# A change to a kernel

A Trainium2 kernel in Tile. Each change is traced through the code before it is run; then its result is given, and at the end why.

## The inputs

From the reference program:

~~~python
D_MODEL = 1024
BATCH = 1
SEQ = 512
DEPTH = 2
PLE_DIM = 256
N_A_LAYERS = DEPTH // 2
N_B_LAYERS = DEPTH - N_A_LAYERS
GDN_HEADS = 8
GDN_HEAD_DIM = 128
GDN_WIDTH = GDN_HEADS * GDN_HEAD_DIM
CONV_WIDTH = 4
GDN_CHUNK = 64
SB_HEADS = 8
SB_HEAD_DIM = 128
SB_WIDTH = SB_HEADS * SB_HEAD_DIM
SB_BLOCK = 128
FFN_HIDDEN = -(-8 * D_MODEL // (3 * 256)) * 256
EPS = 1e-6
DEPTH_2 = 1
D_FF = 2816
RMS_EPS = 1e-6
N_DIR = 2
D_HYENA = 512
HYENA_ORDER = 2
HYENA_BANDS = 16
HYENA_EMB = 2 * HYENA_BANDS + 1
HYENA_FFN = 64
HYENA_MIN_DECAY = abs(math.log(1e-2)) / 1.5
HYENA_MAX_DECAY = abs(math.log(1e-2)) / 0.3
FILTER_EPS = 1e-6
D_RWKV = 512
RWKV_HEAD = 64
RWKV_HEADS = D_RWKV // RWKV_HEAD
DECAY_LORA = 64
AAA_LORA = 64
GATE_LORA = 160
GN_EPS = 64e-5
N_HY_IN = 3 * D_HYENA
N_RW_IN = 3 * D_RWKV + N_DIR * (DECAY_LORA + AAA_LORA) + GATE_LORA
N_GATE = 2 * D_MODEL
N_IN = N_HY_IN + N_RW_IN + N_GATE
_drawn_inputs = setup_inputs
def setup_inputs(seed=0):
    out = dict(first_inputs(seed))
    for name, value in second_inputs(seed + 1).items():
        if name != "x":
            out[name + "_2"] = value
    return out
def setup_inputs(seed=0):
    import zlib
    import numpy as np
    out = dict(_drawn_inputs(seed))
    spreads = {}
    factors = {'ln_ffn': 2.996,
     'ln_ple': 33.27,
     'gdn_norm': 3.526,
     'kv_norm': 4.689,
     'k_norm': 8.0,
     'sb_q_norm': 8.0,
     'ffn1_norm_2': 3.922,
     'rw_w2_2': 5.85,
     'rw_a0_2': 3.274,
     'rw_k_k_2': 175.245,
     'rw_k_a_2': 21.95,
     'rw_ln_w_2': 39.335,
     'rw_ln_b_2': 64.0,
     'ffn2_norm_2': 5.167,
     'hy_conv_b_2': 26.103,
     'hy_ffn_b1_2': 3.421,
     'hy_ffn_b2_2': 2.826,
     'hy_sin_freq_2': 5.809,
     'hy_ffn_b3_2': 3.948,
     'hy_decay_2': 4.111}
    for name, (base, spread) in spreads.items():
        noise = np.random.default_rng([zlib.crc32(name.encode()), seed]).standard_normal(out[name].shape)
        drawn = base * np.exp(spread * noise) if base else spread * noise
        out[name] = __import__('jax').numpy.asarray(drawn.astype(out[name].dtype))
    for name, factor in factors.items():
        out[name] = (out[name] * factor).astype(out[name].dtype)
    return out
~~~

## The kernel

This version passes the check below. Parts that the changes do not touch are left out, as marked.

~~~python
import heapq
import math
from contextlib import ExitStack, contextmanager
import numpy as np
import concourse.bass as bass
import concourse.tile as tile
from concourse import mybir
F32 = mybir.dt.float32
F32R = mybir.dt.float32r
AF = mybir.ActivationFunctionType
ALU = mybir.AluOpType
AX = mybir.AxisListType
PSUM = bass.MemoryType.PSUM
T = 512
D = 1024
KT = D // 128
HID = 2816
HT = HID // 128
EPS = 1e-6
TWO_PI = (6.28125, 0.0019350051879882812, 3.019916050561733e-07)
PI_LO = 3.1415925
def _view_shape(shape, pat, kw):
# ... lines 23 to 53 left out
class View:
    def __init__(self, base, ops, shape, dtype):
        self.base, self.ops, self.shape, self.dtype = base, ops, tuple(shape), dtype
    def _v(self, op, shape, dtype=None):
        return View(self.base, self.ops + (op,), shape, dtype or self.dtype)
    def __getitem__(self, key):
        shape = np.broadcast_to(np.int8(0), self.shape)[key].shape
        return self._v(lambda a: a[key], shape)
    def rearrange(self, pat, **kw):
        return self._v(lambda a: a.rearrange(pat, **kw), _view_shape(self.shape, pat, kw))
    def bitcast(self, dt):
        return self._v(lambda a: a.bitcast(dt), self.shape, dt)
    def to_broadcast(self, shape):
        return self._v(lambda a: a.to_broadcast(list(shape)), shape)
    def real(self):
        a = self.base.place()
        for op in self.ops:
            a = op(a)
        return a
class Tile(View):
    def __init__(self, pool, shape, dtype, name):
        View.__init__(self, self, (), shape, dtype)
        self.pool, self.name = pool, name
        self.lastw, self.readers, self.uses = None, [], 0
        self.left, self.slot, self.until, self.at, self.last = 0, None, 0.0, None, None
    def place(self):
        if self.at is None:
            p = self.pool
            self.at = p.real.tile([128, p.cols], self.dtype, tag=f"{p.name}{self.slot}", name=f"{p.name}{self.slot}")
# ... lines 83 to 92 left out
class Pool:
    def __init__(self, name, n, cols, space=None, reserve=0, fifo=False):
        self.name, self.n, self.cols, self.space, self.reserve, self.fifo = name, n, cols, space, reserve, fifo
        self.free = [(0.0, i) for i in range(n)]
        self.real = None
        self.order, self.head = [], 0
class Op:
    __slots__ = ("eng", "meth", "args", "kw", "prio", "cost", "deps", "users", "tiles", "new", "ndep", "ready", "func", "drains", "load", "end", "start", "idx", "turn", "cols", "kind", "ins", "flex", "slow")
ACT_SETS = {
# ... lines 102 to 106 left out
ACT_ANY = ("Copy", "Identity", "Square", "Abs", "Relu")
LAT = {"tensor": {"scalar": 197.0, "vector": 197.0, "tensor": 0.0},
# ... lines 109 to 112 left out
TICK, COLS = 10240 / 3, 3100.0
class Recorder:
    def __init__(self):
        self.ops, self.pools = [], {}
        for e in ("vector", "scalar", "gpsimd", "any", "tensor", "sync"):
            setattr(self, e, Engine(self, e))
    def pool(self, name, n, cols, **kw):
        self.pools[name] = Pool(name, n, cols, **kw)
    def tile(self, pool, shape, dtype, name):
        return Tile(self.pools[pool], shape, dtype, name)
    def add(self, eng, meth, args, kw):
# ... lines 124 to 143 left out
        op.tiles, op.new = [], []
# ... lines 145 to 166 left out
        def n(v):
            p = 1
            for s in v.shape[1:]:
                p *= s
            return p
# ... lines 172 to 213 left out
    def lane(self, a, b):
        i = len(self.ops)
        yield
        ops = self.ops[i:]
        w = [o.cost if o.eng == "tensor" else 40.0 for o in ops]
        at, step = a, (b - a) / max(sum(w), 1.0)
        for o, x in zip(ops, w):
            o.turn = at
            at += x * step
    def merge(self, i):
        for r, o in enumerate(sorted(self.ops[i:], key=lambda o: (o.turn, o.idx))):
            o.prio = i + r
    def schedule(self, near=60, switch=120, window=4000, thin=400, stay=20, spare=400.0):
        ops = self.ops
        for p in self.pools.values():
# ... lines 229 to 395 left out
    def emit(self, nc, tc, es):
        for p in self.pools.values():
            kw = {"space": p.space} if p.space is not None else {}
            p.real = es.enter_context(tc.tile_pool(name=p.name, bufs=1, **kw))
        real = lambda a: a.real() if isinstance(a, View) else a
        with tc.manual_schedule():
            for op in self.out:
                if op.load:
                    nc.scalar.preload_act_table_set(op.load)
                f = getattr(getattr(nc, op.eng), op.meth)
                op.ins = f(*[real(a) for a in op.args], **{k: real(a) for k, a in op.kw.items()})
class Engine:
    def __init__(self, rec, name):
        self._rec, self._name = rec, name
    def __getattr__(self, meth):
        return lambda *a, **kw: self._rec.add(self._name, meth, a, kw)
class K:
    def __init__(self, A):
# ... lines 414 to 426 left out
        self.vecs = nc.tile("vecs", [128, NVEC], F32, "vecs")
        nc.sync.dma_start(out=self.vecs, in_=A["vecs"])
        self.ident = self.c128("ident")
# ... lines 430 to 432 left out
        m16 = nc.tile("c1", [128, 2, 128], F32, "m16")
# ... lines 434 to 442 left out
    def c128(self, name, shape=None):
        return self.nc.tile("c128", shape or [128, 128], F32, name)
    def t(self, dt=F32, shape=None, name="t"):
        return self.nc.tile("t", shape or [128, T], dt, name)
    def q(self, shape=None, name="q"):
        return self.nc.tile("q", shape or [128, 128], F32, name)
    def bank(self):
        return self.nc.tile("m", [128, T], F32, "m")
    def sbank(self, shape=None):
        return self.nc.tile("s", shape or [128, T], F32, "s")
    def vec(self, name, i=0):
        o = VEC[name][0] + i
        return self.vecs[:, o:o + 1]
    def weight(self, ap, m=128):
        nc = self.nc
        p, n = ap.shape
        raw = nc.tile("wr", [128, 1024], F32, "wr")
        nc.sync.dma_start(out=raw[:p, :n], in_=ap)
        wh = nc.tile("wh", [128, 1024], F32R, "wh")
        nc.scalar.activation(wh[:p, :n], raw[:p, :n], AF.Copy)
        wl = nc.tile("wl", [128, 1024], F32R, "wl")
        nc.any.tensor_sub(wl[:p, :n], raw[:p, :n], wh[:p, :n].bitcast(F32))
        return wh[:p, :n].rearrange("p (k m) -> p k m", m=m), wl[:p, :n].rearrange("p (k m) -> p k m", m=m)
    def split(self, src, scale=None, src2=None):
        nc = self.nc
        hi = self.t(F32R, name="hi")
        lo = self.t(F32R, name="lo")
        if scale is None:
            nc.scalar.activation(hi, src, AF.Copy)
            nc.vector.tensor_sub(lo, src, hi.bitcast(F32))
        else:
            nc.scalar.activation(hi, src, AF.Copy, scale=scale)
            nc.vector.scalar_tensor_tensor(lo, src, scale, hi.bitcast(F32), op0=ALU.mult, op1=ALU.subtract)
        return hi, lo
    def split_h(self, gname):
        return [self.split(self.h[k], self.vec(gname, k)) for k in range(KT)]
    def mm3(self, out, xs, units):
        nc = self.nc
        blocks = [(w[0][:, j], w[1][:, j]) for w in units for j in range(w[0].shape[1])]
        n = len(blocks)
        for i, ((wh, wl), (xh, xl)) in enumerate(zip(blocks, xs)):
            p = xh.shape[0]
            nc.tensor.matmul(out, lhsT=wh, rhs=xh, start=(i == 0), stop=False)
            nc.tensor.matmul(out, lhsT=wh, rhs=xl, start=False, stop=False)
            nc.tensor.matmul(out, lhsT=wl, rhs=xh, start=False, stop=(i == n - 1))
    def rsqrt(self, x, out):
        nc = self.nc
        nc.scalar.activation(out, x, AF.Ln)
        nc.scalar.activation(out, out, AF.Exp, scale=-0.5)
        a = self.t(name="rs")
        sl = tuple([slice(0, out.shape[0])])
        a = a[:out.shape[0], :out.shape[1]] if len(out.shape) == 2 else a
        nc.vector.tensor_mul(a, out, out)
        nc.vector.scalar_tensor_tensor(a, a, -0.5, x, op0=ALU.mult, op1=ALU.mult)
        nc.vector.scalar_tensor_tensor(out, a, 1.5, out, op0=ALU.add, op1=ALU.mult)
# ... lines 498 to 507 left out
        ps = self.sbank()
        nc.tensor.matmul(ps, lhsT=self.ones, rhs=acc, start=True, stop=True)
# ... lines 510 to 544 left out
        ps = []
# ... lines 546 to 572 left out
    def bcast_rows(self, src):
        nc = self.nc
        hl = self.t(F32R, name="hl")
        nc.scalar.activation(hl, src, AF.Copy)
        for o in (0, 64):
            nc.vector.tensor_sub(hl[o + 32:o + 40], src[o:o + 8], hl[o:o + 8].bitcast(F32))
        return hl
# ... lines 580 to 593 left out
    def l2(self, src, eps, scale, out):
        nc = self.nc
        sq = self.t(name="sq")
        nc.scalar.activation(sq, src, AF.Square)
        ps = self.sbank()
        nc.tensor.matmul(ps, lhsT=self.ones, rhs=sq, start=True, stop=True)
        x = self.t(name="l2x")
        nc.vector.tensor_scalar(x, ps, eps, None, op0=ALU.add)
        y = self.t(name="l2y")
        self.rsqrt(x, y)
        nc.vector.scalar_tensor_tensor(out, src, scale, y, op0=ALU.mult, op1=ALU.mult)
    def solve_base(self, ats, neg):
        nc = self.nc
        w = ats[0].shape[2]
        nm = sum(a.shape[1] for a in ats)
        small = (lambda n: self.q([128, nm, 16], n)) if nm <= 8 else (lambda n: self.t(shape=[128, nm, 16], name=n))
        gj = 4 if nm <= 8 else 2
        ct = small("ct")
        o = 0
        for a in ats:
            n = a.shape[1]
            tmp = self.t(shape=[128, n, w], name="ctt")
            nc.any.tensor_mul(tmp, a, neg[:, None, :].to_broadcast([128, n, w]))
            nc.vector.tensor_reduce(ct[:, o:o + n, :], tmp.rearrange("p c (b s) -> p c s b", s=16), axis=AX.X, op=ALU.add)
            o += n
        nc.vector.tensor_add(ct[:, :nm], ct[:, :nm], self.dl16[:, None, :].to_broadcast([128, nm, 16]))
        xc = small("xc")
        nc.vector.tensor_copy(xc[:, :nm], self.dl16[:, None, :].to_broadcast([128, nm, 16]))
        for g in range(16 // gj - 1, -1, -1):
            pb = self.sbank([128, gj, nm, 16])
            for j in range(gj - 1, -1, -1):
                s = gj * g + j
                if s == 15:
                    continue
                nc.tensor.matmul(pb[:, j], lhsT=self.sel16[s // 4][:, s % 4], rhs=ct[:, :nm], start=True, stop=True)
            for j in range(gj - 1, -1, -1):
                s = gj * g + j
                if s == 15:
                    continue
                tmp = small("xt")
                nc.vector.tensor_mul(tmp[:, :nm, s:], xc[:, :nm, s:], pb[:, j, :, s:])
                nc.vector.tensor_reduce(xc[:, :nm, s:s + 1], tmp[:, :nm, s:], axis=AX.X, op=ALU.add)
        return xc
    def solve_x(self, xc, n):
        nc = self.nc
        x = self.t(name="X").rearrange("p (c r) -> p c r", c=4)[:, :n]
        nc.vector.tensor_mul(
            x.rearrange("p c (b s) -> p c b s", s=16),
            xc[:, :, None, :].to_broadcast([128, n, 8, 16]),
            self.bm16[:, None, :].to_broadcast([128, n, 128]).rearrange("p c (b s) -> p c b s", s=16))
        y = self.t(name="Y").rearrange("p (c r) -> p c r", c=4)[:, :n]
        py = self.sbank([128, 4, 128])
        for c in range(n):
            nc.tensor.transpose(py[:, c], x[:, c], self.ident)
        nc.scalar.activation(y, py[:, :n], AF.Copy)
        return x, y
    def gdn(self):
        nc = self.nc
        A = self.A
# ... lines 653 to 690 left out
        sc = nc.tile("c1", [128, 6, 4, 8], F32, "gsc")
# ... lines 692 to 703 left out
        for hp in range(4):
            st = []
            for hd in (2 * hp, 2 * hp + 1):
# ... lines 707 to 729 left out
                E = self.t(name="E").rearrange(c4, c=4)
# ... lines 731 to 769 left out
            for i, hd in enumerate((2 * hp, 2 * hp + 1)):
                at, qkt, qd, kbg, kdc, bv = st[i]
                X, Y = self.solve_x(xc[:, 4 * i:4 * i + 4], 4)
                for lvl in range(3):
# ... lines 774 to 778 left out
                    Q = self.t(name="Q").rearrange(c4, c=4)
# ... lines 780 to 795 left out
                S = None
                for c in range(4):
# ... lines 798 to 806 left out
                    if c < 3:
# ... lines 808 to 814 left out
                        S = S2
# ... lines 816 to 838 left out
    def head_rms(self, p, x, gain, eps, scale):
        nc = self.nc
        sq = self.t(name="sq")
        nc.scalar.activation(sq, x, AF.Square)
        ps = self.sbank()
        nc.tensor.matmul(ps, lhsT=self.ones, rhs=sq, start=True, stop=True)
        m = self.t(name="hm")
        nc.vector.tensor_scalar(m, ps, scale, eps, op0=ALU.mult, op1=ALU.add)
        y = self.t(name="hy")
        self.rsqrt(m, y)
        nc.vector.scalar_tensor_tensor(x, x, gain, y, op0=ALU.mult, op1=ALU.mult)
        return x
    def attn(self):
        nc = self.nc
        A = self.A
# ... lines 854 to 920 left out
    def range_sin(self, out, x, p):
        nc = self.nc
        n = self.t(name="rk")[:p]
        big = 12582912.0
        nc.vector.tensor_scalar(n, x, 1.0 / (2.0 * math.pi), big, op0=ALU.mult, op1=ALU.add)
        nc.vector.tensor_scalar(n, n, big, None, op0=ALU.subtract)
        for c in TWO_PI:
            nc.vector.scalar_tensor_tensor(x, n, -c, x, op0=ALU.mult, op1=ALU.add)
        nc.vector.tensor_scalar(x, x, -PI_LO, PI_LO, op0=ALU.max, op1=ALU.min)
        nc.scalar.activation(out, x, AF.Sin)
    def hy_mlp(self):
        nc = self.nc
        A = self.A
        w12 = self.t(name="w12")
        nc.sync.dma_start(out=w12[:64, :128], in_=A["hy_w12"])
        fe = self.t(name="feats")
        nc.sync.dma_start(out=fe[:33], in_=A["hy_feats"])
        x = fe[:33]
        w = w12[:33, 0:64]
        for j in range(2):
            ps = self.sbank()
            nc.tensor.matmul(ps[:64], lhsT=w, rhs=x, start=True, stop=True)
            arg = self.t(name="arg")
            nc.vector.tensor_scalar(arg[:64], ps[:64], self.vec(f"hy_b{j + 1}")[:64], self.vec("hy_freq")[:64], op0=ALU.add, op1=ALU.mult)
            s = self.t(name="sinh")
            self.range_sin(s[:64], arg[:64], 64)
            x, w = s[:64], w12[:64, 64:128]
        nc.vector.memset(s[64:65], 1.0)
        hi = self.t(F32R, name="hi")
        nc.scalar.activation(hi[:65], s[:65], AF.Copy)
        lo = self.t(F32R, name="lo")
        nc.vector.tensor_sub(lo[:65], s[:65], hi[:65].bitcast(F32))
        self.hy_h = (hi, lo)
    def hy_filter(self, o):
        nc = self.nc
        A = self.A
# ... lines 957 to 959 left out
        for d in range(2):
# ... lines 961 to 966 left out
            for i in range(4):
                ts = slice(128 * i, 128 * i + 128)
                ps = self.bank()
                nc.tensor.matmul(ps, lhsT=hh[:65, ts], rhs=wh, start=True, stop=False)
                nc.tensor.matmul(ps, lhsT=hl[:65, ts], rhs=wh, start=False, stop=False)
                nc.tensor.matmul(ps, lhsT=hh[:65, ts], rhs=wl, start=False, stop=True)
                e = self.t(name="de")
                nc.scalar.activation(e, dec, AF.Exp, scale=self.vec("hy_t", i))
                nc.vector.tensor_mul(e, e, ps)
                if d == 1 and i == 0:
                    nc.vector.memset(e[0:1], 0.0)
# ... lines 978 to 985 left out
        nc.tensor.matmul(pn, lhsT=self.ones, rhs=acc, start=True, stop=True)
        nx = self.t(name="nx")
        nc.vector.tensor_scalar(nx, pn, float(2 * T // 2) ** 2, 1e-6 * float(T) ** 2, op0=ALU.mult, op1=ALU.add)
        rs = self.t(name="nrs")
        self.rsqrt(nx, rs)
        dr = self.t(name="dr")
        nc.sync.dma_start(out=dr, in_=A["hy_bias_d"][o:o + 1, :].to_broadcast([128, T]))
        nc.vector.tensor_scalar(dr, dr, 1.0 / T, None, op0=ALU.mult)
        sums, difs = [], []
        for i in range(4):
            f, b = taps[0][i], taps[1][i]
            s = self.t(name="fs")
            nc.any.tensor_add(s, f, b)
            sums.append(self.split(s))
            d = self.t(name="fd")
            nc.any.tensor_sub(d, f, b)
            difs.append(self.split(d))
        out = []
        for kt in range(2):
            wh, wl = self.weight(A["dft"][kt])
            part = []
            for j, src in enumerate((sums, sums, difs, difs)):
                ps = self.bank()
                self.mm3(ps, src[2 * (j % 2):2 * (j % 2) + 2], [(wh[:, 2 * j:2 * j + 2], wl[:, 2 * j:2 * j + 2])])
                e = self.t(name="kp")
                nc.vector.tensor_mul(e, ps, rs)
                part.append(e)
            nc.any.tensor_add(part[0], part[0], dr)
            mid = None
            if kt == 0:
                pm = self.bank()
                self.mm3(pm[0:1], sums[0:2], [(wh[:, 4:6, 0:1], wl[:, 4:6, 0:1])])
                mid = [self.t(name="km")[0:1] for _ in range(2)]
                nc.vector.tensor_mul(mid[0], pm[0:1], rs[0:1])
                nc.vector.tensor_add(mid[0], mid[0], dr[0:1])
                nc.scalar.activation(mid[1], part[3][0:1], AF.Copy)
                for j, f in enumerate((0.5, 0.5, 0.0, 0.0)):
                    nc.scalar.activation(part[j][0:1], part[j][0:1], AF.Copy, scale=f)
            c, s = self.t(name="kc"), self.t(name="ks")
            nc.any.tensor_add(c, part[0], part[1])
            nc.any.tensor_sub(part[0], part[0], part[1])
            nc.any.tensor_add(s, part[2], part[3])
            nc.any.tensor_sub(part[3], part[3], part[2])
            out.append(((c, s), (part[0], part[3]), mid))
        return out
    def hy_conv(self, xs, kf):
        nc = self.nc
        A = self.A
        yc, ys = [[], []], [[], []]
        for kt in range(2):
            wh, wl = self.weight(A["dft"][kt])
            z = []
            for g in range(2):
                pe, po = self.bank(), self.bank()
                for j, ps in enumerate((pe, po)):
                    k = 4 * g + 2 * j
                    self.mm3(ps, xs[2 * j:2 * j + 2], [(wh[:, k:k + 2], wl[:, k:k + 2])])
                e = self.t(name="ze")
                nc.scalar.activation(e, pe, AF.Copy)
# ... lines 1045 to 1050 left out
                z.append((p, m))
            mid = kf[kt][2]
            rows = []
            if mid:
                es = self.t(name="zr")[0:1]
# ... lines 1056 to 1087 left out
        for par in range(2):
            wh, wl = self.weight(A["idft"][par])
            for h in range(2):
                po = self.bank()
                self.mm3(po, yc[par] + ys[par], [(wh[:, 4 * h:4 * h + 4], wl[:, 4 * h:4 * h + 4])])
                yield po
    def to_time(self, tiles, even=False):
        for tt in range(4):
            pt = self.sbank([128, 4, 128])
            o = 256 * (tt % 2) + tt // 2
            cols = slice(o, min(o + 256, T), 2) if even else slice(128 * tt, 128 * tt + 128)
            for c in range(4):
                self.nc.tensor.transpose(pt[:, c], tiles[c][:, cols], self.ident)
            yield pt.rearrange("p c t -> p (c t)")
    def hy_in(self, xs, r):
        nc = self.nc
        A = self.A
        out = []
        for g in (0, 2, 1):
# ... lines 1107 to 1117 left out
            if g == 1:
                out.append(self.move(uc, True))
                continue
            ts = []
            for p in self.to_time(uc, True):
                x = self.t(name="x1")
                nc.scalar.activation(x, p, AF.Copy)
                ts += self.move([x], True)
            out.append(ts)
        return out
    def hyena(self, x1, v, x2, t0, t1):
        nc = self.nc
        at = lambda f: t0 + f * (t1 - t0)
        with nc.lane(t0, at(0.2)):
            self.hy_mlp()
            kf = self.hy_filter(0)
        with nc.lane(at(0.2), at(0.5)):
            vs = [self.split(x) for x in self.move(v, False)]
            zs = []
            for i, po in enumerate(self.hy_conv(vs, kf)):
                z = self.t(name="z")
                nc.vector.tensor_mul(z, po, self.move([x1[i]], False)[0])
                zs.append(self.split(z))
        with nc.lane(at(0.5), at(0.7)):
            kf = self.hy_filter(1)
        with nc.lane(at(0.7), t1):
            y2 = []
            for po in self.hy_conv(zs, kf):
                y = self.t(name="y2")
                nc.scalar.activation(y, po, AF.Copy)
                y2.append(y)
            out = []
            for i, p in enumerate(self.to_time(y2)):
                z = self.t(name="z")
                even = lambda a: a.rearrange("p (h i w) -> p w h i", w=2, h=2)
                nc.vector.tensor_mul(even(z), p.rearrange("p (w h i) -> p w h i", w=2, h=2), even(self.move([x2[i]], False)[0]))
                out.append(self.split(z))
        return out
    def load_sel16(self):
        self.sel16 = []
        for g in range(4):
            t = self.t(name="sel16")
            self.nc.sync.dma_start(out=t, in_=self.A[f"sel16_{g}"])
            self.sel16.append(t.rearrange("p (s m) -> p s m", s=4))
    def rwkv_c0(self):
        nc = self.nc
        c0 = self.q([128, 16], "c0")
        o0, o1 = VEC["rw_mu0"][0], VEC["rw_mu1"][0]
        nc.vector.scalar_tensor_tensor(c0, self.vecs[:, o0:o0 + 16], 1.0, self.vecs[:, o1:o1 + 16], op0=ALU.subtract, op1=ALU.add)
        nc.vector.tensor_scalar(c0, c0, -1.0, None, op0=ALU.mult)
        self.c0 = c0
    def rwkv_in(self, xs, r, ms):
        nc = self.nc
        A = self.A
        c0 = self.c0
        out = []
        for m in ms:
# ... lines 1175 to 1179 left out
            nc.vector.tensor_mul(u[:p], pu[:p], r[:p])
            s = self.t(name="rs%d" % m)
            nc.scalar.activation(s[:p], u[:p], AF.Copy, scale=c0[:p, m:m + 1])
            nc.vector.scalar_tensor_tensor(s[:p, 1:], u[:p, :T - 1], self.vec("rw_mu0", m)[:p], s[:p, 1:], op0=ALU.mult, op1=ALU.add)
# ... lines 1184 to 1186 left out
    def rwkv_pre(self, xs, r):
        nc = self.nc
        A = self.A
        self.load_sel16()
        self.rwkv_c0()
        wd, ad, *gd = self.rwkv_in(xs, r, range(12, 16))
        nc.scalar.activation(wd, wd, AF.Tanh)
        for g in gd:
            nc.scalar.activation(g[:80], g[:80], AF.Sigmoid)
        cst = self.t(name="rmk")
        nc.sync.dma_start(out=cst, in_=A["rw_mask"])
        m64 = self.t(name="m64")
        nc.sync.dma_start(out=m64, in_=A["rw_m64"])
        rm = self.t(name="rm")
        nc.vector.memset(rm, 1.0)
        nc.vector.memset(rm.rearrange("p (c t) -> p c t", t=64)[:, :, 0:1], 0.0)
        oka = self.q([128, 4], "oka")
        nc.vector.tensor_scalar(oka, self.vecs[:, VEC["rw_k_a"][0]:VEC["rw_k_a"][0] + 4], -1.0, 1.0, op0=ALU.mult, op1=ALU.add)
        self.rw = wd, ad, gd, cst.rearrange("p (c h t) -> p c h t", c=4, h=2), m64, rm, oka
    def rwkv_pair(self, p, rkv, t0, t1):
        nc = self.nc
        A = self.A
        C = math.exp(-0.5)
        wd, ad, gd, mask, m64, rm, oka = self.rw
        bm64, nbm64, lv16, lv32 = [m64[:, 64 * j:64 * j + 64] for j in range(4)]
        bones = m64[:, 256:384]
        hp = (slice(0, 64), slice(64, 128))
        br = (hp[1], hp[0])
        c4 = lambda t, g: t[:, 256 * g:256 * g + 256].rearrange("p (c t) -> p c t", c=4)
        t4 = lambda name: [self.t(shape=[128, 4, 2, 64], name=name) for _ in range(2)]
        t8 = lambda name: self.t(shape=[128, 8, 64], name=name)
        at_ = lambda f: t0 + f * (t1 - t0)
        cs = slice(128 * p, 128 * p + 128)
        st = []
        with nc.lane(t0, at_(0.25)):
            Rp, Kp, Vp = rkv
            lora = self.q(name="rw2")
            nc.sync.dma_start(out=lora, in_=A["rw_w2"][:, cs])
            lora_a = self.q(name="ra2")
            nc.sync.dma_start(out=lora_a, in_=A["rw_a2"][:, cs])
            kk = self.t(name="kk")
            nc.scalar.activation(kk, Kp, AF.Copy, scale=self.vec("rw_k_k", p))
            sq = self.t(name="sq")
            nc.scalar.activation(sq, kk, AF.Square)
            pn = self.sbank()
            nc.tensor.matmul(pn, lhsT=bones, rhs=sq, start=True, stop=True)
            x = self.t(name="kx")
            nc.vector.tensor_scalar(x, pn, 1e-24, None, op0=ALU.max)
            y = self.t(name="ky")
            self.rsqrt(x, y)
            nc.vector.tensor_mul(kk, kk, y)
            bon = None
            for d in range(2):
                rev = (lambda a: a[:, ::-1]) if d else (lambda a: a)
                ds = hp[d]
                pw = self.sbank()
                nc.tensor.matmul(pw, lhsT=lora[ds], rhs=wd[ds], start=True, stop=True)
                sg = self.t(name="sg")
                nc.scalar.activation(rev(sg), pw, AF.Sigmoid, bias=self.vec("rw_w0", 4 * d + p))
                pa = self.sbank()
                nc.tensor.matmul(pa, lhsT=lora_a[ds], rhs=ad[ds], start=True, stop=True)
                a = self.t(name="a")
                nc.scalar.activation(rev(a), pa, AF.Sigmoid, bias=self.vec("rw_a0", 4 * d + p))
                H = self.t(name="H")
                nc.vector.tensor_tensor_scan(H, rm, sg, 0.0, op0=ALU.mult, op1=ALU.add)
                nc.any.tensor_sub(sg, H, sg)
                eG = self.t(name="eG")
                nc.scalar.activation(eG, H, AF.Exp, scale=-C)
                gC = self.q([128, 8, 1], "gC")
                nc.vector.tensor_copy(gC, eG.rearrange("p (c t) -> p c t", t=64)[:, :, 63:64])
                nc.scalar.activation(sg, sg, AF.Exp, scale=-C)
                nc.scalar.activation(H, H, AF.Exp, scale=C)
                AR = t4("AR")
                for g in range(2):
                    nc.vector.tensor_mul(AR[g][:, :, 0, :], c4(rev(kk), g), c4(sg, g))
                    nc.vector.tensor_mul(AR[g][:, :, 1, :], c4(rev(Rp), g), c4(eG, g))
                KB = t4("KB")
                be = self.t(name="be")
                nc.any.tensor_mul(be, rev(kk), a)
                for g in range(2):
                    for h in range(2):
                        nc.vector.tensor_mul(KB[g][hp[h], :, 1 - h, :], c4(be, g)[hp[h]], c4(H, g)[hp[h]])
                nc.vector.tensor_scalar(a, a, self.vec("rw_k_a", p), oka[:, p:p + 1], op0=ALU.mult, op1=ALU.add)
                nc.vector.tensor_mul(a, a, rev(Kp))
                for g in range(2):
                    for h in range(2):
                        nc.vector.tensor_mul(KB[g][hp[h], :, h, :], c4(a, g)[hp[h]], c4(H, g)[hp[h]])
                if d == 0:
                    bon = a
                else:
                    nc.any.tensor_add(bon, bon, rev(a))
                if d:
                    vr = self.t(name="vr")
                    nc.scalar.activation(vr, rev(Vp), AF.Copy)
                else:
                    vr = Vp
                VU = t4("VU")
                pt = self.sbank([128, 8, 64])
                for c in range(8):
                    for h in range(2):
                        nc.tensor.matmul(pt[hp[h], c], lhsT=vr[hp[h], 64 * c:64 * c + 64], rhs=self.ident[hp[h], hp[h]], start=True, stop=True)
                for h in range(2):
                    for g in range(2):
                        nc.scalar.activation(VU[g][hp[h], :, h], pt[hp[h], 4 * g:4 * g + 4], AF.Copy)
                at, ak = t8("at"), t8("ak")
                amr, kbt = [], []
                for h in range(2):
                    am = t8("amr")
                    for g in range(2):
                        pm = self.sbank([128, 4, 2, 64])
                        for c in range(4):
                            nc.tensor.matmul(pm[:, c], lhsT=KB[g][hp[h], c].rearrange("p k t -> p (k t)"), rhs=AR[g][hp[h], c], start=True, stop=True)
                        gs = slice(4 * g, 4 * g + 4)
                        nc.vector.tensor_mul(at[br[h], gs], pm[br[h], :, 0], mask[br[h], :, 0])
                        nc.vector.tensor_mul(ak[hp[h], gs], pm[hp[h], :, 0], mask[hp[h], :, 0])
                        nc.vector.tensor_mul(am[:, gs], pm[:, :, 1], mask[:, :, 1])
                    amr.append(am)
                    pt = self.sbank([128, 8, 64])
                    for c in range(8):
                        nc.tensor.transpose(pt[:, c], KB[c // 4][hp[h], c % 4].rearrange("p k t -> p (k t)"), self.ident[hp[h], hp[h]])
                    kt = t8("kbt")
                    nc.scalar.activation(kt, pt, AF.Copy)
                    kbt.append(kt)
                st.append((AR, VU, at, ak, amr, kbt, gC))
            nc.vector.scalar_tensor_tensor(bon, bon, self.vec("rw_r_k", p), Rp, op0=ALU.mult, op1=ALU.mult)
            pb = self.sbank()
            nc.tensor.matmul(pb, lhsT=bones, rhs=bon, start=True, stop=True)
            nc.vector.tensor_mul(bon, Vp, pb)
            bon = self.move([bon], True)[0]
        with nc.lane(at_(0.25), at_(0.40)):
            xc = self.solve_base([s[2] for s in st], nbm64)
        Ys = []
        for d in range(2):
            at = st[d][2]
            with nc.lane(at_(0.40), at_(0.60)):
                X = t8("X")
                nc.vector.tensor_mul(X.rearrange("p c (b s) -> p c b s", s=16),
                                     xc[:, 8 * d:8 * d + 8, None, :].to_broadcast([128, 8, 4, 16]),
                                     bm64[:, None, :].to_broadcast([128, 8, 64]).rearrange("p c (b s) -> p c b s", s=16))
                pY = self.sbank([128, 8, 64])
                for c in range(8):
                    for q in hp:
                        nc.tensor.matmul(pY[q, c], lhsT=X[q, c], rhs=self.ident[q, q], start=True, stop=True)
                Y = t8("Y")
                nc.scalar.activation(Y, pY, AF.Copy)
                for lvl, lm in enumerate((lv16, lv32)):
                    al = t8("al")
                    nc.any.tensor_mul(al, at, lm[:, None, :].to_broadcast([128, 8, 64]))
                    pq = self.sbank([128, 8, 64])
                    for c in range(8):
                        for q in hp:
                            nc.tensor.matmul(pq[q, c], lhsT=al[q, c], rhs=X[q, c], start=True, stop=True)
                    Q = t8("Q")
                    nc.scalar.activation(Q, pq, AF.Copy)
                    py = self.sbank([128, 8, 64])
                    for c in range(8):
                        for q in hp:
                            nc.tensor.matmul(py[q, c], lhsT=Q[q, c], rhs=Y[q, c], start=True, stop=True)
                    if lvl == 0:
                        px = self.sbank([128, 8, 64])
                        for c in range(8):
                            for q in hp:
                                nc.tensor.matmul(px[q, c], lhsT=Y[q, c], rhs=Q[q, c], start=True, stop=True)
                        nc.vector.tensor_sub(X, X, px)
                        nc.vector.tensor_sub(Y, Y, py)
                    else:
                        nc.vector.tensor_sub(Y, py, Y)
                Ys.append(Y)
        yds = []
        for d in range(2):
            AR, VU, at, ak, amr, kbt, gC = st[d]
            Y = Ys[d]
            with nc.lane(at_(0.60), at_(0.97)):
                yd = t8("yd")
                S = None
                for c in range(8):
                    g, cc = divmod(c, 4)
                    vu = VU[g][:, cc]
                    if c:
                        Sg = self.q([128, 64], "Sg")
                        nc.gpsimd.tensor_scalar(Sg, S, gC[:, c], None, op0=ALU.mult)
                    pP = self.sbank([128, 64])
                    for h in range(2):
                        if c:
                            nc.tensor.matmul(pP[br[h]], lhsT=AR[g][hp[h], cc, 0], rhs=S[hp[h]], start=True, stop=False)
                        nc.tensor.matmul(pP[br[h]], lhsT=ak[hp[h], c], rhs=vu[hp[h], h], start=(c == 0), stop=True)
                    P = self.q([128, 64], "P")
                    nc.vector.tensor_copy(P, pP)
# ... lines 1375 to 1379 left out
                    if c < 7:
                        pS = self.sbank([128, 64])
                        for h in range(2):
                            nc.tensor.matmul(pS[hp[h]], lhsT=kbt[h][:, c], rhs=vu[:, h], start=True, stop=True)
                        S2 = self.q([128, 64], "S")
                        if c:
                            nc.vector.scalar_tensor_tensor(S2, pS, gC[:, c], Sg, op0=ALU.mult, op1=ALU.add)
                        else:
                            nc.vector.tensor_scalar(S2, pS, gC[:, c], None, op0=ALU.mult)
                    po = self.sbank([128, 64])
                    for h in range(2):
                        if c:
                            nc.tensor.matmul(po[hp[h]], lhsT=S[hp[h]], rhs=AR[g][hp[h], cc, 1], start=True, stop=False)
                        nc.tensor.matmul(po[hp[h]], lhsT=vu[:, h], rhs=amr[h][:, c], start=(c == 0), stop=True)
                    nc.scalar.activation(yd[:, c], po, AF.Copy)
                    if c < 7:
                        S = S2
                yds.append(yd.rearrange("p c t -> p (c t)"))
        with nc.lane(at_(0.97), t1):
            y = yds[0]
            nc.any.tensor_add(y, y, yds[1][:, ::-1])
            g2 = []
            for j in range(2):
                t = self.q(name="g2")
                nc.sync.dma_start(out=t[:80], in_=A["rw_g2"][80 * j:80 * j + 80, cs])
                g2.append(t)
            return self.rwkv_out(p, y, bon, gd, g2, bones)
    def rwkv_out(self, p, y, bon, gd, g2, bones):
        nc = self.nc
        pm = self.sbank()
        nc.tensor.matmul(pm, lhsT=bones, rhs=y, start=True, stop=True)
        nc.vector.scalar_tensor_tensor(y, pm, -1.0 / 64, y, op0=ALU.mult, op1=ALU.add)
        sq = self.t(name="sq")
        nc.scalar.activation(sq, y, AF.Square)
        pv = self.sbank()
        nc.tensor.matmul(pv, lhsT=bones, rhs=sq, start=True, stop=True)
        x = self.t(name="gx")
        nc.vector.tensor_scalar(x, pv, 1.0 / 64, 64e-5, op0=ALU.mult, op1=ALU.add)
        rs = self.t(name="gr")
        self.rsqrt(x, rs)
        nc.vector.tensor_mul(y, y, rs)
        nc.vector.tensor_scalar(y, y, self.vec("rw_ln_w", p), self.vec("rw_ln_b", p), op0=ALU.mult, op1=ALU.add)
        nc.any.tensor_add(y, y, self.move([bon], False)[0])
        pg = self.sbank()
        for j in range(2):
            nc.tensor.matmul(pg, lhsT=g2[j][:80], rhs=gd[j][:80], start=(j == 0), stop=(j == 1))
        nc.vector.tensor_mul(y, y, pg)
        return y
    def mix(self):
        nc = self.nc
        A = self.A
# ... lines 1431 to 1434 left out
        L = LANES
# ... lines 1436 to 1446 left out
        with nc.lane(*L["gates"]):
            for w in (A["w_in_ghy"], A["w_in_grw"]):
                gates.append([])
                for m in range(KT):
# ... lines 1451 to 1454 left out
                    nc.scalar.activation(g, g, AF.Sigmoid)
                    gates[-1] += self.move([g], True)
        rw = []
        for p in range(4):
            t0, t1 = L[f"rw{p}"]
            if p > 1:
                with nc.lane(t0 - 3, t0):
                    rkv[p] = self.move(rkv[p], False)
            rw.append(self.rwkv_pair(p, rkv[p], t0, t1))
        hy = self.hyena(x1, v, x2, *L["hyena"])
        mg = []
        with nc.lane(*L["hy_out"]):
            for m in range(KT):
                g = self.move([gates[0][m]], False)[0]
                po = self.bank()
                self.mm3(po, hy, [self.weight(A["hy_out"][m])])
                nc.vector.tensor_mul(g, g, po)
                mg.append(g)
        with nc.lane(*L["rw_out"]):
            rw = [self.split(y) for y in rw]
            for m in range(KT):
                g = self.move([gates[1][m]], False)[0]
                po = self.bank()
                self.mm3(po, rw, [self.weight(A["rw_out"][m])])
                nc.vector.tensor_mul(g, g, po)
                nc.any.tensor_add(g, g, mg[m])
                mg[m] = self.split(g)
        nc.merge(first)
        self.h = self.move(self.h, False)
        self.out_proj(mg, A["w_out_2"])
    def out_proj(self, xs, w):
        nc = self.nc
        for m in range(KT):
            po = self.bank()
            self.mm3(po, xs, [self.weight(w[m])])
            nc.vector.tensor_add(self.h[m], po, self.h[m])
    def move(self, tiles, out):
        r = []
        for x in tiles:
            t = self.nc.tile("d", [128, T], F32, "spill") if out else self.t(name="back")
            self.nc.sync.dma_start(out=t, in_=x)
            r.append(t)
        return r
    def final(self):
        nc = self.nc
        self.stats()
        for k in range(KT):
            o = self.t(name="o")
            nc.vector.scalar_tensor_tensor(o, self.h[k], self.vec("final_norm_2", k), self.rstd, op0=ALU.mult, op1=ALU.mult)
            nc.sync.dma_start(out=self.A["out"][k * 128:(k + 1) * 128, :], in_=o)
    def dump(self):
        for k in range(KT):
            self.nc.sync.dma_start(out=self.A["out"][k * 128:(k + 1) * 128, :], in_=self.h[k])
NBIG = 82
SCHED = {'spare': 0}
RES = {"t": 12, "q": 4, "m": 1, "s": 2}
BANKS = 3
LANES = {"in": (0, 36), "hy_in": (20, 150), "rkv1": (130, 160), "rkv2": (200, 250), "rkv3": (250, 300), "gates": (150, 300),
         "rw0": (36, 165), "rw1": (165, 300), "rw2": (300, 420), "rw3": (420, 540), "hyena": (280, 510), "hy_out": (510, 540),
         "rw_out": (540, 560)}
PHASES = ["gdn", "ffn0", "ple0", "attn", "ffn1", "ple1", "ffn2", "mix", "ffn3", "final"]
def body(nc, tc, A, phases=PHASES):
    k = K(A)
    for ph in phases:
        if ph == "ffn0" or ph == "ffn1":
            k.ffn(f"ln_ffn{ph[-1]}", f"ffn_w_in{ph[-1]}", f"ffn_w_out{ph[-1]}", False)
        elif ph == "ffn2":
            k.ffn("ffn1_norm_2", "ffn1_w_gu_2", "ffn1_w_down_2", True)
# ... lines 1523 to 1538 left out
VEC = {}
# ... lines 1540 to 1549 left out
NVEC = _cols
def lay_w(w, m=128):
    k, n = w.shape
    return np.ascontiguousarray(w.reshape(k // 128, 128, n // m, m).transpose(2, 1, 0, 3).reshape(n // m, 128, k // 128 * m))
EVEN = np.arange(T).reshape(T // 2, 2).T.reshape(-1)
def feats():
    f = np.float32
    pos = np.arange(T, dtype=f)
    t = (pos / f(T - 1))[:, None]
    ang = (f(2.0 * math.pi / T) * pos)[:, None]
    bands = np.linspace(1e-4, 15, 16, dtype=f)[None]
    return np.concatenate([t, np.cos(bands * ang), -np.sin(bands * ang)], axis=1).astype(f)
def col(v):
    return np.ascontiguousarray(v.reshape(-1, 128).T)
def lay(i):
# ... lines 1565 to 1605 left out
    def pad(x):
        o = np.zeros((128, 1), np.float32)
        o[:len(x), 0] = x
        return o
# ... lines 1610 to 1624 left out
    ct, st = np.cos(ang), np.sin(ang)
# ... lines 1626 to 1649 left out
    a["rw_mask"] = np.tile(np.concatenate([p < t, p <= t], axis=1).astype(np.float32), (1, 4))
# ... lines 1651 to 1665 left out
def kernel(**inputs):
# ... lines 1667 to 1670 left out
    for name, a in lay(inputs).items():
        arrays[f"in_{name}"] = a
        A[name] = nc.dram_tensor(f"in_{name}", a.shape, F32, kind="ExternalInput").ap()
    A["out"] = nc.dram_tensor("out_0", (D, T), F32, kind="ExternalOutput").ap()
# ... lines 1675 to 1679 left out
~~~

## The check

Each version is built for the chip and then run in the instruction-level simulator with its race detector on. The run must end, and the outputs must be finite and agree with the reference within bounds. A version can fail by a data race, a semaphore race, a deadlock, NaN or inf, wrong values, a read of memory that it has not written, or a refusal by the build. The simulator fills memory that was never written with NaN and refuses most reads of bytes that still belong to an earlier tile. Tile gives a tile its slot at its first write; tiles of one tag take their slots in the order in which the code first writes them, while other ready work may be reordered; a deadlock over slots is found when the kernel is built. The race detector takes semaphore waits and drains, with what follows from them, as order. Queue order serves between TensorE's matmuls and transposes, except in the row-tile case below; on another engine it does not order a compute instruction's write after an earlier compute instruction's read, whatever the distance. It also counts as data races, when nothing orders them, two engines on one PSUM bank and 32-partition quadrant, reads included; two matmuls from different row tiles of one tiling mode into one bank and quadrant; and two Pool instructions in which different Q7 cores both read or both write the same 16 partitions, the cores being counted from each operand's start partition. A wait on an engine's compute instruction covers its earlier compute instructions. Most reads of SBUF or PSUM bytes last written under another tensor's name are refused, padding included.

## Change 1, to the kernel above

~~~diff
--- before.py
+++ after.py
@@ -606,7 +606,7 @@
         nc = self.nc
         w = ats[0].shape[2]
         nm = sum(a.shape[1] for a in ats)
-        small = (lambda n: self.q([128, nm, 16], n)) if nm <= 8 else (lambda n: self.t(shape=[128, nm, 16], name=n))
+        small = lambda n, dt=F32: nc.tile("q" if nm <= 8 else "t", [128, nm, 16], dt, n)
         gj = 4 if nm <= 8 else 2
         ct = small("ct")
         o = 0
@@ -617,6 +617,9 @@
             nc.vector.tensor_reduce(ct[:, o:o + n, :], tmp.rearrange("p c (b s) -> p c s b", s=16), axis=AX.X, op=ALU.add)
             o += n
         nc.vector.tensor_add(ct[:, :nm], ct[:, :nm], self.dl16[:, None, :].to_broadcast([128, nm, 16]))
+        ch, cl = small("ch", F32R), small("cl", F32R)
+        nc.scalar.activation(ch, ct, AF.Copy)
+        nc.vector.tensor_sub(cl, ct, ch.bitcast(F32))
         xc = small("xc")
         nc.vector.tensor_copy(xc[:, :nm], self.dl16[:, None, :].to_broadcast([128, nm, 16]))
         for g in range(16 // gj - 1, -1, -1):
@@ -625,7 +628,8 @@
                 s = gj * g + j
                 if s == 15:
                     continue
-                nc.tensor.matmul(pb[:, j], lhsT=self.sel16[s // 4][:, s % 4], rhs=ct[:, :nm], start=True, stop=True)
+                nc.tensor.matmul(pb[:, j], lhsT=self.sel16[s // 4][:, s % 4], rhs=ch, start=True, stop=False)
+                nc.tensor.matmul(pb[:, j], lhsT=self.sel16[s // 4][:, s % 4], rhs=cl, start=False, stop=True)
             for j in range(gj - 1, -1, -1):
                 s = gj * g + j
                 if s == 15:
@@ -990,7 +994,8 @@
         self.rsqrt(nx, rs)
         dr = self.t(name="dr")
         nc.sync.dma_start(out=dr, in_=A["hy_bias_d"][o:o + 1, :].to_broadcast([128, T]))
-        nc.vector.tensor_scalar(dr, dr, 1.0 / T, None, op0=ALU.mult)
+        nc.any.tensor_mul(nx, nx, rs)
+        nc.vector.scalar_tensor_tensor(dr, dr, 1.0 / T, nx, op0=ALU.mult, op1=ALU.mult)
         sums, difs = [], []
         for i in range(4):
             f, b = taps[0][i], taps[1][i]
@@ -1008,7 +1013,7 @@
                 ps = self.bank()
                 self.mm3(ps, src[2 * (j % 2):2 * (j % 2) + 2], [(wh[:, 2 * j:2 * j + 2], wl[:, 2 * j:2 * j + 2])])
                 e = self.t(name="kp")
-                nc.vector.tensor_mul(e, ps, rs)
+                nc.scalar.activation(e, ps, AF.Copy)
                 part.append(e)
             nc.any.tensor_add(part[0], part[0], dr)
             mid = None
@@ -1016,8 +1021,7 @@
                 pm = self.bank()
                 self.mm3(pm[0:1], sums[0:2], [(wh[:, 4:6, 0:1], wl[:, 4:6, 0:1])])
                 mid = [self.t(name="km")[0:1] for _ in range(2)]
-                nc.vector.tensor_mul(mid[0], pm[0:1], rs[0:1])
-                nc.vector.tensor_add(mid[0], mid[0], dr[0:1])
+                nc.vector.tensor_add(mid[0], pm[0:1], dr[0:1])
                 nc.scalar.activation(mid[1], part[3][0:1], AF.Copy)
                 for j, f in enumerate((0.5, 0.5, 0.0, 0.0)):
                     nc.scalar.activation(part[j][0:1], part[j][0:1], AF.Copy, scale=f)
@@ -1027,7 +1031,7 @@
             nc.any.tensor_add(s, part[2], part[3])
             nc.any.tensor_sub(part[3], part[3], part[2])
             out.append(((c, s), (part[0], part[3]), mid))
-        return out
+        return out, rs
     def hy_conv(self, xs, kf):
         nc = self.nc
         A = self.A
@@ -1130,21 +1134,22 @@
         at = lambda f: t0 + f * (t1 - t0)
         with nc.lane(t0, at(0.2)):
             self.hy_mlp()
-            kf = self.hy_filter(0)
+            kf, rs = self.hy_filter(0)
         with nc.lane(at(0.2), at(0.5)):
             vs = [self.split(x) for x in self.move(v, False)]
             zs = []
             for i, po in enumerate(self.hy_conv(vs, kf)):
-                z = self.t(name="z")
-                nc.vector.tensor_mul(z, po, self.move([x1[i]], False)[0])
-                zs.append(self.split(z))
+                x = self.move([x1[i]], False)[0]
+                nc.any.tensor_mul(x, x, rs)
+                nc.vector.tensor_mul(x, x, po)
+                zs.append(self.split(x))
         with nc.lane(at(0.5), at(0.7)):
-            kf = self.hy_filter(1)
+            kf, rs = self.hy_filter(1)
         with nc.lane(at(0.7), t1):
             y2 = []
             for po in self.hy_conv(zs, kf):
                 y = self.t(name="y2")
-                nc.scalar.activation(y, po, AF.Copy)
+                nc.vector.tensor_mul(y, po, rs)
                 y2.append(y)
             out = []
             for i, p in enumerate(self.to_time(y2)):
@@ -1158,7 +1163,9 @@
         for g in range(4):
             t = self.t(name="sel16")
             self.nc.sync.dma_start(out=t, in_=self.A[f"sel16_{g}"])
-            self.sel16.append(t.rearrange("p (s m) -> p s m", s=4))
+            u = self.t(F32R, name="sel16r")
+            self.nc.scalar.activation(u, t, AF.Copy)
+            self.sel16.append(u.rearrange("p (s m) -> p s m", s=4))
     def rwkv_c0(self):
         nc = self.nc
         c0 = self.q([128, 16], "c0")
@@ -1202,6 +1209,8 @@
         nc.vector.memset(rm.rearrange("p (c t) -> p c t", t=64)[:, :, 0:1], 0.0)
         oka = self.q([128, 4], "oka")
         nc.vector.tensor_scalar(oka, self.vecs[:, VEC["rw_k_a"][0]:VEC["rw_k_a"][0] + 4], -1.0, 1.0, op0=ALU.mult, op1=ALU.add)
+        wd, ad = self.move([wd, ad], True)
+        gd = self.move(gd, True, 80)
         self.rw = wd, ad, gd, cst.rearrange("p (c h t) -> p c h t", c=4, h=2), m64, rm, oka
     def rwkv_pair(self, p, rkv, t0, t1):
         nc = self.nc
@@ -1236,6 +1245,7 @@
             self.rsqrt(x, y)
             nc.vector.tensor_mul(kk, kk, y)
             bon = None
+            wd, ad = self.move([wd, ad], False)
             for d in range(2):
                 rev = (lambda a: a[:, ::-1]) if d else (lambda a: a)
                 ds = hp[d]
@@ -1275,19 +1285,6 @@
                     bon = a
                 else:
                     nc.any.tensor_add(bon, bon, rev(a))
-                if d:
-                    vr = self.t(name="vr")
-                    nc.scalar.activation(vr, rev(Vp), AF.Copy)
-                else:
-                    vr = Vp
-                VU = t4("VU")
-                pt = self.sbank([128, 8, 64])
-                for c in range(8):
-                    for h in range(2):
-                        nc.tensor.matmul(pt[hp[h], c], lhsT=vr[hp[h], 64 * c:64 * c + 64], rhs=self.ident[hp[h], hp[h]], start=True, stop=True)
-                for h in range(2):
-                    for g in range(2):
-                        nc.scalar.activation(VU[g][hp[h], :, h], pt[hp[h], 4 * g:4 * g + 4], AF.Copy)
                 at, ak = t8("at"), t8("ak")
                 amr, kbt = [], []
                 for h in range(2):
@@ -1307,17 +1304,17 @@
                     kt = t8("kbt")
                     nc.scalar.activation(kt, pt, AF.Copy)
                     kbt.append(kt)
-                st.append((AR, VU, at, ak, amr, kbt, gC))
+                st.append((AR, at, ak, amr, kbt, gC))
             nc.vector.scalar_tensor_tensor(bon, bon, self.vec("rw_r_k", p), Rp, op0=ALU.mult, op1=ALU.mult)
             pb = self.sbank()
             nc.tensor.matmul(pb, lhsT=bones, rhs=bon, start=True, stop=True)
             nc.vector.tensor_mul(bon, Vp, pb)
             bon = self.move([bon], True)[0]
         with nc.lane(at_(0.25), at_(0.40)):
-            xc = self.solve_base([s[2] for s in st], nbm64)
+            xc = self.solve_base([s[1] for s in st], nbm64)
         Ys = []
         for d in range(2):
-            at = st[d][2]
+            at = st[d][1]
             with nc.lane(at_(0.40), at_(0.60)):
                 X = t8("X")
                 nc.vector.tensor_mul(X.rearrange("p c (b s) -> p c b s", s=16),
@@ -1354,9 +1351,23 @@
                 Ys.append(Y)
         yds = []
         for d in range(2):
-            AR, VU, at, ak, amr, kbt, gC = st[d]
+            AR, at, ak, amr, kbt, gC = st[d]
             Y = Ys[d]
             with nc.lane(at_(0.60), at_(0.97)):
+                rev = (lambda a: a[:, ::-1]) if d else (lambda a: a)
+                if d:
+                    vr = self.t(name="vr")
+                    nc.scalar.activation(vr, rev(Vp), AF.Copy)
+                else:
+                    vr = Vp
+                VU = t4("VU")
+                pt = self.sbank([128, 8, 64])
+                for c in range(8):
+                    for h in range(2):
+                        nc.tensor.matmul(pt[hp[h], c], lhsT=vr[hp[h], 64 * c:64 * c + 64], rhs=self.ident[hp[h], hp[h]], start=True, stop=True)
+                for h in range(2):
+                    for g in range(2):
+                        nc.scalar.activation(VU[g][hp[h], :, h], pt[hp[h], 4 * g:4 * g + 4], AF.Copy)
                 yd = t8("yd")
                 S = None
                 for c in range(8):
@@ -1403,7 +1414,8 @@
                 t = self.q(name="g2")
                 nc.sync.dma_start(out=t[:80], in_=A["rw_g2"][80 * j:80 * j + 80, cs])
                 g2.append(t)
-            return self.rwkv_out(p, y, bon, gd, g2, bones)
+            y = self.rwkv_out(p, y, bon, self.move(gd, False, 80), g2, bones)
+            return self.move([y], True)[0]
     def rwkv_out(self, p, y, bon, gd, g2, bones):
         nc = self.nc
         pm = self.sbank()
@@ -1471,7 +1483,7 @@
                 nc.vector.tensor_mul(g, g, po)
                 mg.append(g)
         with nc.lane(*L["rw_out"]):
-            rw = [self.split(y) for y in rw]
+            rw = [self.split(y) for y in self.move(rw, False)]
             for m in range(KT):
                 g = self.move([gates[1][m]], False)[0]
                 po = self.bank()
@@ -1488,11 +1500,11 @@
             po = self.bank()
             self.mm3(po, xs, [self.weight(w[m])])
             nc.vector.tensor_add(self.h[m], po, self.h[m])
-    def move(self, tiles, out):
+    def move(self, tiles, out, rows=128):
         r = []
         for x in tiles:
             t = self.nc.tile("d", [128, T], F32, "spill") if out else self.t(name="back")
-            self.nc.sync.dma_start(out=t, in_=x)
+            self.nc.sync.dma_start(out=t[:rows], in_=x[:rows])
             r.append(t)
         return r
     def final(self):
@@ -1506,7 +1518,7 @@
         for k in range(KT):
             self.nc.sync.dma_start(out=self.A["out"][k * 128:(k + 1) * 128, :], in_=self.h[k])
 NBIG = 82
-SCHED = {'spare': 0}
+SCHED = {}
 RES = {"t": 12, "q": 4, "m": 1, "s": 2}
 BANKS = 3
 LANES = {"in": (0, 36), "hy_in": (20, 150), "rkv1": (130, 160), "rkv2": (200, 250), "rkv3": (250, 300), "gates": (150, 300),
~~~

### Trace

1. The diff, hunk by hunk.
- `solve_base`, `small`: takes a dtype; pool "q" if `nm <= 8`, else "t"; shape `[128, nm, 16]`.
- `solve_base`: new F32R tiles `ch`, `cl` split from `ct`.
- `solve_base`: each `pb[:, j]` matmul becomes a two-matmul group over `ch` and `cl`.
- `hy_filter`: `nx` becomes `nx*rs`; `dr` is scaled by `nx/T`; `rs` is dropped from `e` and `mid[0]`; `rs` is returned.
- `hyena`: `rs` multiplies the reloaded `x1` tile and `y2`.
- `load_sel16`: four F32R copies `sel16r` in pool "t".
- `rwkv_pre`: `wd`, `ad` spilled to pool "d"; `gd` spilled with 80 rows.
- `rwkv_pair`: `wd`, `ad` reloaded per pair; the `vr`/`VU`/`pt` block moves to lane 0.60–0.97; `st` loses one entry; `gd` reloaded with 80 rows; `y` spilled.
- `mix`: `rw` reloaded before `split`.
- `move`: new `rows` argument. `SCHED = {}`.

2. Left out: `add`, `place`, `schedule`, most of `gdn`, `hy_conv`, `hy_filter`, `rwkv_in`, `mix`, lines 1375–1379 of `rwkv_pair`, and the pool sizes. Nothing is assumed about them.

3. F32R tiles in pool "q". `gj = 4 if nm <= 8` serves the `gdn` call: `xc[:, 4 * i:4 * i + 4]` for i = 0, 1 gives nm = 8. There `ch` and `cl` are 8×16 = 128 columns, the size of the `[128, 128]` default of `q`. In `rwkv_pair`, nm = 8+8 = 16, so 256 columns go into a 512-column "t" tile. Does a slot accept a new dtype? `place` runs `p.real.tile([128, p.cols], self.dtype, tag=...)` per Tile, so each tile brings its own dtype under the slot's tag. Both dtypes are 4 bytes, so slot sizes do not change. `ch` is written by `activation(ch, ct, AF.Copy)` and `cl` by `tensor_sub(cl, ct, ch.bitcast(F32))`, over all nm×16 columns, before any matmul reads them.

4. Operand types of the new matmuls. Both operands are now F32R: `lhsT` is a view of `u`, `rhs` is `ch` or `cl`. Would a DMA have to cast? The DMA still lands in the F32 tile `t`; ScalarE writes `u`. The Trainium skill, DMA: Bandwidth & Descriptors, says a float32r destination always casts and needs the GpSimd queue; no such DMA appears. The spills and reloads of `wd`, `ad`, `gd`, `y` move between F32 "d" tiles and F32 `back` tiles. Output width: 128 columns for nm = 8, 256 for nm = 16, both even and inside one bank; `pb` is 4×128 or 2×256 = 512 fp32. The output covers all 128 partitions from partition 0. `sel16` serves to pick rows; values 0 and 1 would survive rounding, and its contents sit in `lay`.

5. Accumulation groups in `pb`. For nm = 16, g = 7: j = 1 gives s = 15, skipped; j = 0 gives s = 14, start on `ch`, accumulate `cl`. For g = 3: j = 1 (s = 7) start, accumulate; then j = 0 (s = 6) start, accumulate. For g = 0: s = 1, then s = 0. Does a later start spoil an earlier group? The Trainium skill, PSUM — Partial Sum Buffer, says a first matmul clears the written-bits of the bank, not the data, and that matmuls complete in program order. Group j = 1 has both matmuls written before the start of j = 0. The kernel's own scheduler could in principle put j = 0's start between them, when `ch` is ready and `cl` is not. All these matmuls write the same Tile `pb`, and dependency state is kept per Tile (`self.lastw, self.readers`), with one last writer. That field points to writes to one tile being chained in code order; `add` itself is not printed. This stays the open point, with the printed structure on the side of order.

6. Hyena algebra. `rsqrt(nx, rs)` leaves `nx` intact: it writes `out` and `a` only. Then `nx*rs` = sqrt(nx) = 1/rs. Old: part0 = ps·rs + bias/T. New: part0' = ps + bias/(T·rs), so part0'·rs equals the old value. `part[1..3]` and `mid[0]` lack exactly the factor rs; `mid[1]` copies `part[3]`; the factors 0.5 and 0 are linear. Is `rs` constant along partitions? `pn` comes from `lhsT=self.ones`, so every partition holds the same row, indexed by the free dimension. In `hy_filter` the taps have time on partitions (`hh[:65, ts]`) and channels on the free axis. The DFT matmuls contract over partitions and keep the free axis, so `po` of `hy_conv` is also time by channel. The convolution is linear in the filter, and a per-channel factor commutes through it. First order: x·rs·po equals the old `po·x1`. Second order: `y = po·rs` before `to_time`, so the axis is still channels. `kf, rs` is rebound for the second filter. The magnitude changes by a smooth factor in fp32, and nx ≥ 1e-6·512² = 0.26 keeps rs finite.

7. In-place use of `x`. `x` is a fresh `back` tile loaded from the spill `x1[i]`; the spill is untouched. `tensor_mul(x, x, po)` has one PSUM input; `nc.any.tensor_mul(x, x, rs)` has two SBUF inputs, both from partition 0. `activation(e, ps, AF.Copy)` is the only reader of its bank. `mid[0]` reads `pm[0:1]` and `dr[0:1]`, both written.

8. Spills in `rwkv_pre`. `activation(wd, wd, AF.Tanh)` already reads all 128 rows of `wd`. `ad` is read as `ad[ds]` for rows 0–63 and 64–127, so all rows are written. `gd` holds 80 rows: `t[:80]` is stored, reloaded as `[:80]`, and `rwkv_out` reads `gd[j][:80]`. No unwritten row moves. In `rwkv_pair`, `wd, ad` are unpacked from `self.rw` at each call and rebound locally, so pairs 0 to 3 all read the DRAM copies.

9. Indices of `st`. New tuple `(AR, at, ak, amr, kbt, gC)`: `at` is index 1, matching `s[1]` and `st[d][1]`; the unpack has six names. `rev` is redefined inside the later loop from the current `d`.

10. The moved `VU` block. It reads `Vp`, which the earlier lane only reads (`tensor_mul(bon, Vp, pb)`). For d = 0, `vr = Vp`; for d = 1 a reversed copy. The matmuls into `pt[hp[h], c]` use row tile 0 for partitions 0–63 and row tile 64 for partitions 64–127, so different row tiles land in different quadrants. Each is start and stop at once. ScalarE alone reads `pt`. `VU[g][hp[h], :, h]` is written as before; the other half comes from the left-out lines in the chunk loop, which still follow this block in code. Under manual scheduling the semaphores are still generated from the data flow, so no hand-written wait is lost with the removed block.

11. Slot pressure. Four `sel16r` tiles replace the four raw ones as long-lived; the raw ones free after the copy. `wd`, `ad`, two `gd`, the `VU` tiles and the pair outputs leave "t" earlier. Added: `rs` lives through a convolution, `Vp` lives longer, and two more "q" or "t" tiles per solve. Pool "d" gains 8 spills; its size is not printed, so no total can be formed. `spare` goes from 0 to its default 400.0, a scheduling weight whose use is left out.

12. Weighing. No printed line gives a certain fault. The possible ones, in order met: a slot shortage in "d" or "q" at build, a refusal of the F32R matmul form, an interleaving of the `pb` groups. The riskiest new access is the accumulate on `cl` into `pb[:, j]`, closed by the pair standing back to back in code on one tile with one `lastw`. The version is expected to pass.

Verdict before the run: it passes the check (chance of passing: 70 in 100).

### Result

The version passed the check.

## Why change 1 passed

A near version read memory that it had not written, or went out of bounds:

~~~text
RuntimeError: Attempt to read data for sbuf tensor t79_14426 (id: 2333) accessed memory that's potentially conflicting with
  - t79_11990 (line 82, 
~~~

From that version to this one:

~~~diff
--- before.py
+++ after.py
@@ -1210,5 +1210,6 @@
         oka = self.q([128, 4], "oka")
         nc.vector.tensor_scalar(oka, self.vecs[:, VEC["rw_k_a"][0]:VEC["rw_k_a"][0] + 4], -1.0, 1.0, op0=ALU.mult, op1=ALU.add)
-        wd, ad, *gd = self.move([wd, ad, *gd], True)
+        wd, ad = self.move([wd, ad], True)
+        gd = self.move(gd, True, 80)
         self.rw = wd, ad, gd, cst.rearrange("p (c h t) -> p c h t", c=4, h=2), m64, rm, oka
     def rwkv_pair(self, p, rkv, t0, t1):
@@ -1414,5 +1415,5 @@
                 nc.sync.dma_start(out=t[:80], in_=A["rw_g2"][80 * j:80 * j + 80, cs])
                 g2.append(t)
-            y = self.rwkv_out(p, y, bon, self.move(gd, False), g2, bones)
+            y = self.rwkv_out(p, y, bon, self.move(gd, False, 80), g2, bones)
             return self.move([y], True)[0]
     def rwkv_out(self, p, y, bon, gd, g2, bones):
@@ -1500,9 +1501,9 @@
             self.mm3(po, xs, [self.weight(w[m])])
             nc.vector.tensor_add(self.h[m], po, self.h[m])
-    def move(self, tiles, out):
+    def move(self, tiles, out, rows=128):
         r = []
         for x in tiles:
             t = self.nc.tile("d", [128, T], F32, "spill") if out else self.t(name="back")
-            self.nc.sync.dma_start(out=t, in_=x)
+            self.nc.sync.dma_start(out=t[:rows], in_=x[:rows])
             r.append(t)
         return r
~~~

The change spills `gd` to pool "d" and reloads it once per pair. The printed code touches these tiles only in rows 0 to 79: `nc.scalar.activation(g[:80], g[:80], AF.Sigmoid)`, and `rwkv_in` writes `s[:p]`. The tile itself is `[128, T]`, so the other 48 rows keep whatever the slot held before.

The deciding rule comes from the check: most reads of SBUF or PSUM bytes last written under another tensor's name are refused, padding included. The near version ran `wd, ad, *gd = self.move([wd, ad, *gd], True)` with `dma_start(out=t, in_=x)`, which reads all 128 rows. Its message names a read of SBUF tensor `t79_14426` in conflict with `t79_11990`, the same tag of pool "t". It does not name the variable; the two versions differ only in the rows of the `gd` moves, and of these only the store reads SBUF, so the first is a `gd` tile and the second an earlier tenant of that slot.

Here `gd = self.move(gd, True, 80)` with `dma_start(out=t[:rows], in_=x[:rows])` reads only written rows. `self.move(gd, False, 80)` reloads only the rows that were stored, and `rwkv_out` reads `gd[j][:80]`. The kernel before the change never moved `gd`, so no full read existed there. `wd` and `ad` are moved whole: `Tanh` reads all of `wd`, and `ad[ds]` covers both halves.

On a chip the extra rows would likely be copied and never used (not run).

The trace in hindsight. The forecast was right. Step 8 decided it: "`t[:80]` is stored, reloaded as `[:80]`". Step 12 ranked the accumulate on `cl` as riskiest and left out the `gd` spill, where the near version broke.

Step 11 is false where it says that the `VU` tiles leave "t" earlier: the block moved to the lane 0.60–0.97, so they enter "t" later, and the chunk loop still reads them to its end. Its count of 8 spills stands: 2 for `wd` and `ad`, 2 for `gd`, 4 for the pair outputs.

Step 5 rested on the left-out `add`, step 3 on the unprinted nm of `gdn`, step 8 on the unprinted `p` of `rwkv_in`, step 11 on unprinted pool sizes. The pass settles slot supply and the F32R matmul form at the build, and the `pb` grouping for this schedule in the simulator, not on the chip.

To carry over. When a change adds a whole-tile DMA (spill or reload) of a tile from a shared pool, count the partitions its producers write and check that both the store and the reload are cut to those rows.
